# A change to a kernel

A Trainium2 kernel in raw Bass. Each change is traced through the code before it is run; then its result is given, and at the end why.

## The inputs

From the reference program:

~~~python
D_MODEL = 1024
BATCH = 1
SEQ = 256
DEPTH = 1
HEAD_DIM = 64
MOBA_HEADS = 8
MOBA_BLOCK = 256
MOBA_TOPK = 3
MOBA_Q_CHUNK = 16
SWA_Q_HEADS = 8
SWA_KV_HEADS = 2
SWA_WINDOW = 128
MEM_LEN = 256
XATTN_HEADS = 4
XATTN_HEAD_DIM = 128
N_GROUPS = 4
EXPERTS_PER_GROUP = 8
EXPERT_TOPK = 2
D_EXPERT = 256
RMS_EPS = 1e-6
NEG = -1e30
MOBA_WIDTH = MOBA_HEADS * HEAD_DIM
SWA_Q_WIDTH = SWA_Q_HEADS * HEAD_DIM
SWA_KV_WIDTH = SWA_KV_HEADS * HEAD_DIM
IN_SPLITS = (MOBA_WIDTH, MOBA_WIDTH, MOBA_WIDTH,
             SWA_Q_WIDTH, SWA_KV_WIDTH, SWA_KV_WIDTH,
             D_MODEL, D_MODEL)
IN_WIDTH = sum(IN_SPLITS)
kernel_name = "hybrid_moba_swa_gated_hiermoe"
_drawn_inputs = setup_inputs
def setup_inputs(seed: int = 0) -> dict:
    key = jax.random.key(seed)
    ks = jax.random.split(key, 24)
    L, D = DEPTH, D_MODEL
    f32 = jnp.float32
    nrm = lambda k, shape, fan_in: jax.random.normal(k, shape, f32) * (fan_in ** -0.5)
    gain = lambda k, shape: 1.0 + 0.02 * jax.random.normal(k, shape, f32)
    return {
        "x": jax.random.normal(ks[0], (BATCH, SEQ, D), f32),
        "mem": jax.random.normal(ks[1], (BATCH, MEM_LEN, D), f32),
        "mix_norm_g": gain(ks[2], (L, D)),
        "w_in": nrm(ks[3], (L, D, IN_WIDTH), D),
        "moba_out_w": nrm(ks[4], (L, MOBA_WIDTH, D), MOBA_WIDTH),
        "swa_out_w": nrm(ks[5], (L, SWA_Q_WIDTH, D), SWA_Q_WIDTH),
        "swa_sinks": 0.5 * jax.random.normal(ks[6], (L, SWA_Q_HEADS), f32),
        "mix_out_w": nrm(ks[7], (L, D, D), D),
        "xattn_norm_g": gain(ks[8], (L, D)),
        "mem_norm_g": gain(ks[9], (L, D)),
        "xattn_wq": nrm(ks[10], (L, D, XATTN_HEADS * XATTN_HEAD_DIM), D),
        "xattn_wkv": nrm(ks[11], (L, D, 2 * XATTN_HEADS * XATTN_HEAD_DIM), D),
        "xattn_wo": nrm(ks[12], (L, XATTN_HEADS * XATTN_HEAD_DIM, D), XATTN_HEADS * XATTN_HEAD_DIM),
        "ffn_norm_g": gain(ks[13], (L, D)),
        "router_group_w": nrm(ks[14], (L, D, N_GROUPS), D),
        "router_group_b": 0.01 * jax.random.normal(ks[15], (L, N_GROUPS), f32),
        "router_expert_w": nrm(ks[16], (L, D, N_GROUPS * EXPERTS_PER_GROUP), D),
        "router_expert_b": 0.01 * jax.random.normal(ks[17], (L, N_GROUPS * EXPERTS_PER_GROUP), f32),
        "expert_w_gate": nrm(ks[18], (L, N_GROUPS, EXPERTS_PER_GROUP, D, D_EXPERT), D),
        "expert_w_up": nrm(ks[19], (L, N_GROUPS, EXPERTS_PER_GROUP, D, D_EXPERT), D),
        "expert_w_down": nrm(ks[20], (L, N_GROUPS, EXPERTS_PER_GROUP, D_EXPERT, D), D_EXPERT),
        "final_norm_g": gain(ks[21], (D,)),
    }
def setup_inputs(seed=0):
    import zlib
    import numpy as np
    out = dict(_drawn_inputs(seed))
    spreads = {}
    factors = {'xattn_norm_g': 8.0,
     'mem_norm_g': 8.0,
     'router_group_b': 200.0,
     'router_expert_b': 42.488,
     'final_norm_g': 20.814,
     'ffn_norm_g': 8.0}
    for name, (base, spread) in spreads.items():
        noise = np.random.default_rng([zlib.crc32(name.encode()), seed]).standard_normal(out[name].shape)
        drawn = base * np.exp(spread * noise) if base else spread * noise
        out[name] = __import__('jax').numpy.asarray(drawn.astype(out[name].dtype))
    for name, factor in factors.items():
        out[name] = (out[name] * factor).astype(out[name].dtype)
    return out
~~~

## The kernel

This version passes the check below. Parts that the changes do not touch are left out, as marked.

~~~python
from contextlib import ExitStack
import concourse.bass as bass
from concourse import mybir
P = 128
def hybrid_layer(nc, x, mem, mix_norm_g, w_in, moba_out_w, swa_out_w, swa_sinks, mix_out_w, xattn_norm_g,
                 mem_norm_g, xattn_wq, xattn_wkv, xattn_wo, ffn_norm_g, router_group_w, router_group_b,
                 router_expert_w, router_expert_b, expert_w_gate, expert_w_up, expert_w_down,
                 final_norm_g, out):
    F32, F32R = mybir.dt.float32, mybir.dt.float32r
    I32, U32 = mybir.dt.int32, mybir.dt.uint32
    ALU, ACT, AX = mybir.AluOpType, mybir.ActivationFunctionType, mybir.AxisListType
    T, D = x.shape[1], x.shape[2]
    TT, KD = T // P, D // P
# ... lines 14 to 20 stand in the diff
    KF = FE // P
    WIN = 32
    QE = P // WIN
    QUADS = NE // QE
    ROUNDS = T // WIN
    EPS, NEG, BIG = 1e-6, -1e30, -3e38
    UNLISTED = 1000
    CW = 256
    HK = 4
    SK = T + WINDOW
    win = w_in[0].rearrange("(k p) n -> p k n", p=P)
    wkv = xattn_wkv[0].rearrange("(k p) n -> p k n", p=P)
    wq = xattn_wq[0].rearrange("(k p) n -> p k n", p=P)
    wmix = mix_out_w[0].rearrange("(k p) n -> p k n", p=P)
    wa = moba_out_w[0].rearrange("(k p) n -> p k n", p=P)
    wb = swa_out_w[0].rearrange("(k p) n -> p k n", p=P)
    wo = xattn_wo[0].rearrange("(k p) n -> p k n", p=P)
    def both_halves(w, col):
# ... lines 39 to 61 left out
    NW, NS = 3, 3
    GU_CHUNKS, MOE_CHUNKS = KD, KD + KF * 2
    BODY_QUADS = 4
    BODIES, BODY_CHUNKS = QUADS // BODY_QUADS, BODY_QUADS * MOE_CHUNKS
    SLOTS = 24
    LAST_QUAD = BODY_QUADS - 1
# ... lines 68 to 82 left out
    with ctx:
# ... lines 84 to 163 left out
        fin_rows = sb("fin_rows", [P, TT, D], F32, slot_at[0])
# ... lines 165 to 193 left out
        ident = sb("ident", [P, P], F32)
# ... lines 195 to 198 left out
        mean_sq = sb("mean_sq", [P, 4 + 1, TT, 2], F32)
        mean_eps, rnorm = (sb(n, [P, 4 + 1, TT], F32) for n in ("mean_eps", "rnorm"))
# ... lines 201 to 213 left out
        PJ, SC, PT, PO = ([ctx.enter_context(nc.psum_tensor(f"{n}{i}", [P, 512], F32)) for i in range(2)]
                          for n in ("proj", "score", "probt", "attno"))
        LOGIT, LISTED, COUNTS = SC[0], SC[1], PT[0]
        ACC = ((PO[0], PJ[1]), (PO[1], PT[1]))
        HID_T, SEL_T = PT[0][:, 0:KF * P], SC[1][:, 0:T]
        NT_BANKS = (PT[0], PT[1], SC[0], SC[1])
        NT_BANKS3 = (SC[0], SC[1], PT[1], PO[1])
        def sem(name):
            return ctx.enter_context(nc.semaphore(name))
        x_in = [sem(f"x_in{t}") for t in range(TT)]
# ... lines 224 to 226 left out
        w_in_sem = [sem(f"w_loaded{i}") for i in range(NW)]
# ... lines 228 to 235 left out
        sq_done, ms_done, rs_done, xn_done, row_ps, row_set = (
            sem(n) for n in ("sq_done", "ms_done", "rs_done", "xn_done", "row_ps", "row_set"))
# ... lines 238 to 240 left out
                             "mix_hi", "mix_lo"))
        sig_done, mg_part, mg_sum, mg_hi, mg_lo = (
            sem(n) for n in ("sig_done", "mg_part", "mg_sum", "mg_hi", "mg_lo"))
        xscale_set = sem("xscale_set")
        xs_ps, xs_max, xs_exp, xs_inv, xs_norm, xpt_ps, xpt_act, xpt_dve, xpv_ps, ox_hi, ox_lo = (
            sem(n) for n in ("xs_ps", "xs_max", "xs_exp", "xs_inv", "xs_norm", "xpt_ps", "xpt_act", "xpt_dve",
                             "xpv_ps", "ox_hi", "ox_lo"))
        h3_act, h3_dve, r_ew, r_weight, r_posm, r_slots, w_step, logits_ps = (
            sem(n) for n in ("h3_act", "h3_dve", "r_ew", "r_weight", "r_posm", "r_slots", "w_step", "logits_ps"))
        r_step, r_top, r_exp, r_mask, pos_ps, trips_set = (
            sem(n) for n in ("r_step", "r_top", "r_exp", "r_mask", "pos_ps", "trips_set"))
        sel_made, gather_ps, moe_x_sb, selT_ps, selT_sb, chunk_used, silu_done, hid_done = (
            sem(n) for n in ("sel_made", "gather_ps", "moe_x_sb", "selT_ps", "selT_sb", "chunk_used",
                             "silu_done", "hid_done"))
        hidT_ps, hidT_sb, y_act, y_dve, y0_ps = (
            sem(n) for n in ("hidT_ps", "hidT_sb", "y_act", "y_dve", "y0_ps"))
        slots_moved = sem("slots_moved")
        xg_done, res_copied = sem("xg_done"), sem("res_copied")
# ... lines 259 to 265 stand in the diff
        STEPS = HEADS + 3
        FIRST_UNDER = 6
        XS_BANKS = (SC[0], SC[1], PO[0], PO[1])
        UNITS = 2 * PAIRS
        def s_max_count(j):
            return 2 * min(j + 1, PAIRS) + 4 * max(j + 1 - PAIRS, 0)
        def s_exp_count(j):
            return 4 * min(j + 1, PAIRS) + 5 * max(j + 1 - PAIRS, 0)
        @block.sync
        def _(sp):
            def load_half(g):
                if g >= NW:
                    sp.wait_ge(lo_done, g - NW + 1)
                sp.dma_start(w_raw[:, g % NW], halves[g]).then_inc(w_in_sem[g % NW], 16)
            def load_whole(i, body):
                q, c = divmod(i, MOE_CHUNKS)
                s, e0 = slot_of_chunk(i), (body * BODY_QUADS + q) * QE
                if c < GU_CHUNKS:
# ... lines 284 to 287 left out
                sp.dma_start(slots[s][:].unsqueeze(1), src).then_inc(moe_in[s], 16)
            def load_half_rows(c, s, e0, arrived):
                kh, e = divmod(c, QE)
                dst = slots[s][:].rearrange("p (j n) -> p j n", j=2)
                sp.dma_start(dst[:, 0:1], wg_v[kh, :, e0 + e:e0 + e + 1, :]).then_inc(arrived, 16)
                sp.dma_start(dst[:, 1:2], wu_v[kh, :, e0 + e:e0 + e + 1, :]).then_inc(arrived, 16)
            def load_down_pair(c, s, e0, arrived):
                kt, pair = divmod(c - GU_CHUNKS, 2)
                dst = slots[s][:].rearrange("p (e d) -> p e d", e=2)
                for i in range(2):
                    e = e0 + 2 * pair + i
                    sp.dma_start(dst[:, i:i + 1], wd_v[kt, :, e:e + 1, :]).then_inc(arrived, 16)
            def load_first(i):
                if i >= MOE_CHUNKS:
                    load_whole(i, 0)
                elif i < GU_CHUNKS:
                    load_half_rows(i, i, 0, first_in[i])
                else:
                    load_down_pair(i, i, 0, first_in[i])
            def load_last(c):
                s, e0 = slot_of_chunk(LAST_QUAD * MOE_CHUNKS + c), NE - QE
                if c < GU_CHUNKS:
                    load_half_rows(c, s, e0, last_in[c])
                elif c < GU_CHUNKS + 2:
                    load_down_pair(c, s, e0, last_in[c])
                else:
                    half = c - GU_CHUNKS - 2
                    sp.dma_start(slots[s][:].rearrange("p (e d) -> p e d", e=QE),
                                 wd_v[1, :, e0:e0 + QE, half * 512:(half + 1) * 512]).then_inc(last_in[c], 16)
            for t in range(TT):
# ... lines 318 to 325 stand in the diff
            sp.dma_start(wr[:, :, NG:NG + NE], router_expert_w[0].rearrange("(k p) n -> p k n", p=P))\
                .then_inc(wr_in, 16)
            prefetched = 0
            for g in range(NW, NH):
                load_half(g)
                if g >= 12 and g % 3 == 0 and prefetched < 8:
                    load_first(prefetched)
                    prefetched += 1
                if g == 2 * at["merge"] + 2:
                    sp.wait_ge(pv_ps, UNITS)
                    load_first(8)
                if g in (2 * at["kx"] + 4, 2 * at["kx"] + 6):
                    sp.wait_ge(mg_lo, 4)
                    load_first(9 + (g - 2 * at["kx"] - 4) // 2)
                if g in (2 * V1 + 3, 2 * V1 + 4):
                    sp.wait_ge(half_done, 2 * last["qx"] + 2)
                    load_first(11 + g - 2 * V1 - 3)
            assert prefetched == 8
            sp.wait_ge(half_done, 2 * V1 + 2)
            load_first(13)
            load_first(14)
            sp.wait_ge(xpt_ps, XH)
            load_first(15)
            sp.wait_ge(lo_done, NH)
            load_first(16)
            load_first(17)
            for b in range(NS):
                sp.wait_ge(half_done, NH - NS + b + 1)
                load_first(18 + b)
            sp.wait_ge(logits_ps, 1)
            load_first(21)
            load_first(22)
            sp.wait_ge(xg_done, 2 * TT)
            sp.wait_ge(res_copied, 1)
            load_first(23)
            LAST = LAST_QUAD * MOE_CHUNKS
            for i in range(SLOTS, LAST):
                sp.wait_ge(chunk_used, user_before(i))
                load_whole(i, 0)
            sp.wait_ge(trips_set, 1)
            turns = sp.value_load(trips[0:1, 0:1], min_val=BODIES - 1, max_val=BODIES * ROUNDS - 1)
            with sp.Fori(0, turns) as turn:
                for i in range(LAST, LAST + BODY_CHUNKS):
                    sp.wait_ge(chunk_used, turn * BODY_CHUNKS + user_before(i))
                    load_whole(i % BODY_CHUNKS, (turn + i // BODY_CHUNKS) % BODIES)
            for c in range(MOE_CHUNKS):
                sp.wait_ge(chunk_used, turns * BODY_CHUNKS + user_before(LAST + c))
                load_last(c)
# ... lines 374 to 384 stand in the diff
            pool.memset(ident[:], 0.0).then_inc(c_misc, 1)
            pool.memset(mean_sq[:], 0.0)
            pool.memset(ones[:], 1.0).then_inc(c_ones, 1)
            pool.wait_ge(c_misc, 1)
            pool.affine_select(out=ident[:], in_=ident[:], compare_op=ALU.not_equal, fill=1.0, base=0,
                               pattern=[[-1, P]], channel_multiplier=1).then_inc(c_ident, 1)
            pool.memset(mhalf[:], -0.5).then_inc(c_misc, 1)
            for kind in range(2):
                pool.iota(dist[:, kind, 0:P], [[1, P]], base=0, channel_multiplier=-1,
                          allow_small_or_imprecise_dtypes=True).then_inc(c_misc, 1)
                pool.iota(dist[:, kind, P:SK], [[1, T]], base=-P, channel_multiplier=-1,
                          allow_small_or_imprecise_dtypes=True).then_inc(c_misc, 1)
            pool.wait_ge(c_misc, 6)
            for kind in range(2):
                pool.affine_select(out=dist[:, kind, 0:P], in_=dist[:, kind, 0:P], compare_op=ALU.is_ge,
                                   fill=NEG, base=0, pattern=[[-1, P]], channel_multiplier=1).then_inc(c_misc, 1)
                pool.affine_select(out=dist[:, kind, P:SK], in_=dist[:, kind, P:SK], compare_op=ALU.is_ge,
                                   fill=NEG, base=P, pattern=[[-1, T]], channel_multiplier=1).then_inc(c_misc, 1)
# ... lines 403 to 415 left out
            def inverse_root(n):
                for t in range(TT):
                    pool.wait_ge(ms_done, 2 * n + t + 1)
                    pool.tensor_tensor(rnorm[:, n, t:t + 1], mean_eps[:, n, t:t + 1], mhalf[:, 0:1], ALU.pow)\
                        .then_inc(rs_done, 1)
            inverse_root(0)
            pool.wait_ge(c_gain, 2)
            pool.wait_ge(wr_in, 32)
            pool.tensor_tensor(wrg[:], wr[:], gains[:, X3_NORM].unsqueeze(2).broadcast_to([P, KD, NG + NE]),
                               ALU.mult).then_inc(c_misc, 1)
            inverse_root(MEM_NORM)
            for j in range(UNITS):
                pool.wait_ge(s_inv, j + 1)
                for tt in range(TT):
                    cols = slice(0, P) if tt == 0 else slice(P, SK)
                    for hh in range(2):
                        i = 2 * tt + hh
                        pool.tensor_scalar(scores[:, j % 2, hh, cols], scores[:, j % 2, hh, cols],
                                           rinv[:, j % 2, i:i + 1], 1.0, ALU.mult, ALU.mult).then_inc(s_norm, 1)
            inverse_root(X2_NORM)
            for h in range(XH):
                pool.wait_ge(xs_inv, h + 1)
                for tt in range(TT):
                    pool.tensor_scalar(xprob[:, h, tt], xprob[:, h, tt], xinv[:, h, tt:tt + 1], 1.0,
                                       ALU.mult, ALU.mult).then_inc(xs_norm, 1)
            inverse_root(X3_NORM)
            written = 0
            def then(op):
                nonlocal written
                op.then_inc(w_step, 1)
                written += 1
                pool.wait_ge(w_step, written)
            pool.wait_ge(r_ew, 1)
            for t in range(TT):
                pool.tensor_scalar(wfirst[:, t], iota_e[:], e_idf[:, t, 0:1], ew[:, 0, t:t + 1], ALU.is_equal,
                                   ALU.mult).then_inc(w_step, 1)
                written += 1
# ... lines 453 to 459 stand in the diff
            for i, g in enumerate((mem_norm_g, xattn_norm_g, ffn_norm_g)):
                act.dma_start(g_rows[i * KD:(i + 1) * KD, :], g[0].rearrange("(k p) -> k p", p=P)).then_inc(gain_in, 16)
            act.wait_ge(c_misc, 2)
            act.wait_ge(c_ones, 1)
            act.activation(xscale[:, 0:1], mhalf[:, 0:1], ACT.Square)
            act.dma_start(sink_row[:], swa_sinks).then_inc(small_in, 16)
            act.dma_start(br[:, 0:NG], router_group_b).then_inc(small_in, 16)
            act.dma_start(br[:, NG:NG + NE], router_expert_b).then_inc(small_in, 16)
            def squares(n, src, t, half, junk=xn):
                cols = slice(half * 512, (half + 1) * 512)
                act.activation(junk[:, t, cols], src, ACT.Square, scale=float(D) ** -0.5,
                               accum_out=mean_sq[:, n, t, half:half + 1]).then_inc(sq_done, 1)
            def whole_squares(n, rows, t):
                act.activation(xn[:, t], rows[:, t], ACT.Square, scale=float(D) ** -0.5,
                               accum_out=mean_sq[:, n, t, 0:1]).then_inc(sq_done, 1)
            def row_squares(n, rows, t, half):
                act.activation(PO[0][:], rows[:, t, half * 512:(half + 1) * 512], ACT.Square, scale=float(D) ** -0.5,
                               accum_out=mean_sq[:, n, t, half:half + 1]).then_inc(sq_done, 1)
                act.wait_ge(sq_done, 5 + 4 * (n - X2_NORM) + 2 * half + t)
            def unit_hi(n, hi, u):
                act.wait_ge(nt_ps, 4 * n + u + 1)
                for i in range(2):
                    k = 2 * u + i
                    op = act.activation(hi[:, k], NT_BANKS[u][:, i * T:(i + 1) * T], ACT.Copy,
                                        scale=gains[:, n, k:k + 1])
                op.then_inc(nt_hi, 1)
            def split_hi(g):
                if g >= NH:
                    return
                act.wait_ge(w_in_sem[g % NW], 16 * (g // NW + 1))
# ... lines 490 to 492 left out
            def evacuate(c):
                k, i, src = kinds[c], kinds[:c].count(kinds[c]), PJ[c % 2]
                two = src[:].rearrange("p (a n) -> p a n", a=2)
                act.wait_ge(half_done, 2 * c + 2)
                if k == "va":
                    for t in range(TT):
                        act.wait_ge(rs_done, t + 1)
                        op = act.activation(va[:, t, i * CW:(i + 1) * CW], src[:, t * CW:(t + 1) * CW], ACT.Copy,
                                            scale=rnorm[:, 0, t:t + 1])
# ... lines 502 to 508 left out
            def exponentials(j):
                b = j % 2
                act.wait_ge(s_max, s_max_count(j))
                for tt in range(TT):
                    cols = slice(0, P) if tt == 0 else slice(P, SK)
                    for hh in range(2):
                        i = 2 * tt + hh
                        act.activation(scores[:, b, hh, cols], scores[:, b, hh, cols], ACT.Exp,
# ... lines 517 to 519 left out
            def prob_out(j):
# ... lines 521 to 523 left out
                for hh in range(2):
                    act.activation(probT[:, hh], PT[hh][:, 0:SK], ACT.Copy).then_inc(pt_sb, 1)
# ... lines 526 to 528 left out
            act.wait_ge(x_in[0], 16)
# ... lines 530 to 535 left out
            act.wait_ge(w_in_sem[0], 16)
            act.activation(w_hi[0][:, 2:4], w_raw[:, 0, 2:4], ACT.Copy).then_inc(hi_done, 1)
            act.wait_ge(w_in_sem[1], 16)
# ... lines 539 to 542 left out
            act.wait_ge(x_in[1], 16)
            whole_squares(0, xres, 1)
            for c in range(FIRST_UNDER):
# ... lines 546 to 549 left out
                if c == 0:
                    act.wait_ge(mem_in, 16)
                    act.wait_ge(sq_done, TT)
                    for t in range(TT):
                        whole_squares(MEM_NORM, mem_raw, t)
# ... lines 555 to 569 left out
            for u in range(4):
                unit_hi(MEM_NORM, memT_hi, u)
# ... lines 572 to 594 left out
            for m in range(4):
                step(at["mix"] + m)
                if m:
                    unit_hi(X2_NORM, h2T_hi, m - 1)
            step(last["kx"])
            unit_hi(X2_NORM, h2T_hi, 3)
# ... lines 601 to 603 left out
            for half in range(2):
                for t in range(TT):
                    row_squares(X2_NORM, xres, t, half)
# ... lines 607 to 609 left out
            def xexponentials(h):
                act.wait_ge(xs_max, 2 * h + 2)
                for tt in range(TT):
                    act.activation(xprob[:, h, tt], XS_BANKS[h][:, tt * T:(tt + 1) * T], ACT.Exp,
                                   scale=xscale[:, tt:tt + 1], bias=xnmax[:, h, tt:tt + 1],
# ... lines 615 to 625 left out
            for h in range(XH):
                if h % 2 == 0:
# ... lines 628 to 630 left out
                    act.activation(xpT[:, 0], PT[0][:], ACT.Copy).then_inc(xpt_act, 1)
# ... lines 632 to 636 left out
            def h3_out(u):
                act.wait_ge(nt_ps, 4 * X3_NORM + u + 1)
# ... lines 639 to 642 left out
            for t in range(TT):
                row_squares(X3_NORM, xres, t, 0)
            h3_out(2)
            act.wait_ge(ev_dve, evac_count(NC - 1))
            for t in range(TT):
                row_squares(X3_NORM, xres, t, 1)
            for t in range(TT):
                act.wait_ge(rs_done, 2 * X3_NORM + t + 1)
                for h in range(2):
                    runs = slice(h * RUN, (h + 1) * RUN)
                    src = xres[:, t].rearrange("p (q r) -> p r q", r=KD)[:, runs]
                    dst = xg[:, t].rearrange("p (r q) -> p r q", r=KD)[:, runs]
                    act.activation(dst, src, ACT.Copy, scale=rnorm[:, X3_NORM, t:t + 1]).then_inc(xg_done, 1)
# ... lines 656 to 659 left out
            for t in range(TT):
                act.activation(e2[:, t:t + 1], e_top[:, t, 1:2], ACT.Exp, bias=e_neg[:, t:t + 1]).then_inc(r_exp, 1)
            def expert_quad(n):
                act.wait_ge(chunk_used, n * MOE_CHUNKS + GU_CHUNKS)
                act.activation(hid[:], PJ[0][:, 0:FE], ACT.Silu).then_inc(silu_done, 1)
                act.wait_ge(hidT_ps, n + 1)
                act.activation(hidT[:], HID_T.rearrange("p (k s) -> p k s", k=KF), ACT.Copy).then_inc(hidT_sb, 1)
                act.wait_ge(y0_ps, n + 1)
                act.activation(y0_sb[:], SC[0][:], ACT.Copy).then_inc(y_act, 1)
            for q in range(LAST_QUAD):
                expert_quad(q)
            act.wait_ge(trips_set, 1)
            turns = act.value_load(trips[0:1, 0:1], min_val=BODIES - 1, max_val=BODIES * ROUNDS - 1)
            with act.Fori(0, turns) as turn:
                for q in range(LAST_QUAD, LAST_QUAD + BODY_QUADS):
                    expert_quad(turn * BODY_QUADS + q)
            expert_quad(turns * BODY_QUADS + LAST_QUAD)
# ... lines 677 to 688 stand in the diff
                dve.wait_ge(sq_done, sq_count(n, t))
                dve.tensor_scalar(mean_eps[:, n, t:t + 1], mean_sq[:, n, t, 0:1], mean_sq[:, n, t, 1:2], EPS,
                                  ALU.add, ALU.add).then_inc(ms_done, 1)
            def normalise(n, src, tiles=range(TT)):
                for t in range(TT):
                    means(n, t)
                for t in tiles:
                    dve.wait_ge(rs_done, 2 * n + t + 1)
                    dve.tensor_scalar(xn[:, t], src[:, t], rnorm[:, n, t:t + 1], None, ALU.mult).then_inc(xn_done, 1)
            def unit_lo(n, hi, lo, u):
                dve.wait_ge(nt_hi, 4 * n + u + 1)
                for i in range(2):
                    k = 2 * u + i
                    op = dve.scalar_tensor_tensor(out=lo[:, k], in0=NT_BANKS[u][:, i * T:(i + 1) * T],
                                                  scalar=gains[:, n, k:k + 1], in1=hi[:, k].bitcast(F32),
                                                  op0=ALU.mult, op1=ALU.subtract)
                op.then_inc(nt_lo, 1)
# ... lines 706 to 711 left out
            def bias_and_max(j):
# ... lines 713 to 716 left out
                for hh in range(2):
                    h = 2 * (j % PAIRS) + hh
                    dve.scalar_tensor_tensor(out=scores[:, b, hh], in0=dist[:, int(swa)], scalar=2.0 ** -(h + 1),
                                             in1=SC[hh][:, 0:SK], op0=ALU.mult, op1=ALU.add).then_inc(s_bias, 1)
                dve.wait_ge(s_bias, 2 * j + 2)
                for tt in range(TT):
                    cols = slice(0, P) if tt == 0 else slice(P, SK)
                    dve.tensor_reduce(nmax[:, b, tt], scores[:, b, :, cols], axis=AX.X, op=ALU.max,
                                      negate=True).then_inc(s_max, 1)
                if swa:
# ... lines 727 to 732 left out
                    dve.tensor_tensor(sink_arg[:, b].rearrange("p (t h) -> p t h", t=2), nmax[:, b],
                                      sinks[:, h:h + 2].unsqueeze(1).broadcast_to([P, 2, 2]), ALU.add)\
                        .then_inc(s_max, 1)
            sunk = [0]
            def inverse_sums(j):
                b = j % 2
                dve.wait_ge(s_exp, s_exp_count(j))
                if j >= PAIRS:
                    dve.tensor_tensor(rsum[:, b], rsum[:, b], sink_exp[:, b], ALU.add).then_inc(c_sink, 1)
# ... lines 742 to 748 left out
            def evacuate(c):
                k, i, src = kinds[c], kinds[:c].count(kinds[c]), PJ[c % 2]
# ... lines 751 to 758 left out
                elif k == "kvb":
# ... lines 760 to 763 left out
                    for t in range(TT):
                        op = dve.tensor_scalar(vb[:, t], src[:, T + t * P:T + (t + 1) * P], rnorm[:, 0, t:t + 1], None,
# ... lines 766 to 771 left out
            def part_lo(g, part):
                cols = slice(2 * part, 2 * part + 2)
                dve.wait_ge((hi_part, hi_done)[part], g + 1)
                dve.tensor_tensor(w_lo[g][:, cols], w_raw[:, g, cols], w_hi[g][:, cols].bitcast(F32), ALU.subtract)\
# ... lines 776 to 785 left out
            for t in range(TT):
                means(0, t)
            for c in range(FIRST_UNDER):
# ... lines 789 to 803 left out
                if c == 1:
                    normalise(MEM_NORM, mem_raw)
# ... lines 806 to 819 left out
            for u in range(4):
                unit_lo(MEM_NORM, memT_hi, memT_lo, u)
# ... lines 822 to 825 left out
            for m in range(4):
# ... lines 827 to 831 left out
                dve.tensor_tensor(ga, ga, PJ[c % 2][:].rearrange("p (a n) -> p a n", a=2), ALU.mult)\
# ... lines 833 to 837 left out
                dve.tensor_tensor(gb, gb, PT[c % 2][:].rearrange("p (a n) -> p a n", a=2), ALU.mult)\
# ... lines 839 to 841 left out
                dve.tensor_tensor(ga, ga, gb, ALU.add).then_inc(mg_sum, 1)
            def add_residual(src, col):
                dst = xres[:, :, col:col + CW]
                dve.tensor_tensor(dst, dst, src[:].rearrange("p (t n) -> p t n", t=TT), ALU.add).then_inc(ev_dve, 1)
# ... lines 846 to 851 left out
            for c in range(at["mix"], last["mix"] + 1):
                step(c)
                dve.wait_ge(half_done, 2 * c + 2)
                add_residual(PJ[c % 2], (c - at["mix"]) * CW)
                if c > at["mix"]:
                    unit_lo(X2_NORM, h2T_hi, h2T_lo, c - at["mix"] - 1)
            step(last["kx"])
            unit_lo(X2_NORM, h2T_hi, h2T_lo, 3)
            step(at["vx"])
            for t in range(TT):
                means(X2_NORM, t)
            step(at["qx"])
            dve.wait_ge(rs_done, 2 * (X2_NORM + 1))
            dve.tensor_scalar(xscale[:], rnorm[:, X2_NORM], XSCALE, None, ALU.mult).then_inc(xscale_set, 1)
# ... lines 866 to 891 left out
            for h in range(XH):
                if h % 2:
# ... lines 894 to 896 left out
                    dve.tensor_copy(xpT[:, 1], PT[1][:]).then_inc(xpt_dve, 1)
# ... lines 898 to 903 left out
            def h3_out(u):
                dve.wait_ge(nt_ps, 4 * X3_NORM + u + 1)
                dve.tensor_copy(h3T[u][:], NT_BANKS3[u][:].rearrange("p (k q) -> p k q", k=2))\
                    .then_inc(h3_dve, 1)
            for m in range(4):
                c, half = at["xo"] + m // 2, m % 2
                dve.wait_ge(half_done, 2 * c + half + 1)
                add_residual((PT if half else PJ)[c % 2], m * CW)
# ... lines 912 to 914 left out
            for t in range(TT):
                means(X3_NORM, t)
# ... lines 917 to 927 left out
            dve.wait_ge(rs_done, 2 * (X3_NORM + 1))
            dve.wait_ge(logits_ps, 1)
            for t in range(TT):
                mark([t], dve.scalar_tensor_tensor(out=g_log[:, t, 0:NG], in0=LOGIT[:, t * 64:t * 64 + NG],
                                                   scalar=rnorm[:, X3_NORM, t:t + 1], in1=br_all[:, 0:NG],
                                                   op0=ALU.mult, op1=ALU.add))
# ... lines 934 to 936 left out
            for t in range(TT):
                dve.scalar_tensor_tensor(out=logit[:, t], in0=LOGIT[:, t * 64 + NG:t * 64 + NG + NE],
                                         scalar=rnorm[:, X3_NORM, t:t + 1], in1=br_all[:, NG:NG + NE],
                                         op0=ALU.mult, op1=ALU.add)
# ... lines 941 to 949 left out
            mark(both_tiles, dve.scalar_tensor_tensor(out=e_log[:],
                                                      in0=other[:].unsqueeze(3).broadcast_to([P, TT, NG, EPG]),
                                                      scalar=BIG, in1=logit[:].rearrange("p t (g e) -> p t g e", g=NG),
                                                      op0=ALU.mult, op1=ALU.add))
# ... lines 954 to 966 left out
            dve.tensor_tensor(both[:], picked[:, :, 0], picked[:, :, 1], ALU.add).then_inc(r_mask, 1)
# ... lines 968 to 971 left out
            dve.scalar_tensor_tensor(out=posm[:], in0=LISTED[:, 0:TT * NE].rearrange("p (t e) -> p t e", t=TT),
                                     scalar=float(UNLISTED), in1=both[:].bitcast(F32), op0=ALU.add, op1=ALU.mult)\
# ... lines 974 to 979 left out
            one_hots(slice(0, QE))
# ... lines 981 to 986 left out
            mark(both_tiles, dve.tensor_reduce(nover[:], over[:, 0:ROUNDS - 1], axis=AX.X, op=ALU.add))
            after(both_tiles)
            dve.tensor_scalar(trips[:], nover[:], float(BODIES), float(BODIES - 1), ALU.mult, ALU.add).then_inc(trips_set, 1)
            dve.wait_ge(r_exp, 2 * TT)
            mark(both_tiles, dve.scalar_tensor_tensor(out=den[:], in0=e2[:], scalar=1.0, in1=g_sum[:], op0=ALU.add,
# ... lines 992 to 998 left out
            def expert_quad(n, experts, next_experts=None):
                for u in range(4):
                    pair = slice(u % 2 * 2, u % 2 * 2 + 2)
# ... lines 1002 to 1009 left out
                dve.tensor_scalar(posm[:, :, experts], posm[:, :, experts], -float(WIN), None, ALU.add)\
# ... lines 1011 to 1013 left out
                dve.tensor_tensor(hid[:], hid[:], PJ[0][:, FE:2 * FE], ALU.mult).then_inc(hid_done, 1)
# ... lines 1015 to 1018 left out
                dve.wait_ge(chunk_used, n * MOE_CHUNKS + MOE_CHUNKS)
                dve.tensor_copy(y1_sb[:], SC[1][:]).then_inc(y_dve, 1)
            def experts_of(q, body=0):
                return bass.ds(body * (BODY_QUADS * QE) + q * QE, QE)
            for q in range(LAST_QUAD):
                expert_quad(q, experts_of(q), experts_of(q + 1))
            dve.wait_ge(trips_set, 1)
            turns = dve.value_load(trips[0:1, 0:1], min_val=BODIES - 1, max_val=BODIES * ROUNDS - 1)
            with dve.Fori(0, turns) as turn:
                body, next_body = turn % BODIES, (turn + 1) % BODIES
                expert_quad(turn * BODY_QUADS + LAST_QUAD, experts_of(LAST_QUAD, body), experts_of(0, next_body))
                for q in range(LAST_QUAD):
                    expert_quad(turn * BODY_QUADS + (BODY_QUADS + q), experts_of(q, next_body),
                                experts_of(q + 1, next_body))
            expert_quad(turns * BODY_QUADS + LAST_QUAD, experts_of(LAST_QUAD, BODIES - 1))
            dve.wait_ge(fin_in, 16)
            for t in range(TT):
                dve.wait_ge(sq_done, sq_count(X3_NORM, TT - 1) + t + 1)
# ... lines 1037 to 1046 stand in the diff
            def transpose_unit(banks, src, u, t):
                for i in range(2):
                    k = 2 * u + i
                    op = pe.transpose(banks[u][:, i * T + t * P:i * T + (t + 1) * P], src[:, t, k * P:(k + 1) * P],
                                      ident[:])
                return op
            def transpose_normalised(ready):
                for units in ((0, 1), (2, 3)):
                    for t in range(TT):
                        pe.wait_ge(*ready[t])
                        for u in units:
                            op = transpose_unit(NT_BANKS, xn, u, t)
                            if t == TT - 1:
                                op.then_inc(nt_ps, 1)
            def transpose_residual(banks, u, added_count):
                pe.wait_ge(ev_dve, added_count)
                for t in range(TT):
                    op = transpose_unit(banks, xres, u, t)
# ... lines 1065 to 1069 left out
            def half_chunk(g, hi, lo, ready=None, before=0, tiles=1):
# ... lines 1071 to 1073 left out
                ps = PT[c % 2] if own and h else PJ[c % 2]
                if h == 0 and c >= 2:
                    pe.wait_ge(ev_dve if kinds[c - 2] in ON_DVE else ev_act, evac_count(c - 2))
                if g == 2 * at["merge"] + 1:
                    pe.wait_ge(nt_lo, 4 * MEM_NORM + 2)
# ... lines 1079 to 1101 left out
            def pair_scores(j):
# ... lines 1103 to 1107 left out
                for tt in range(TT):
                    for hh in range(2):
                        rows = slice(hh * HD, (hh + 1) * HD)
# ... lines 1111 to 1116 left out
            def pair_transposes(j):
# ... lines 1118 to 1120 left out
                for hh in range(2):
                    for i in range(3):
                        cols = slice(i * P, (i + 1) * P)
                        op = pe.transpose(PT[hh][:, cols], scores[:, j % 2, hh, cols], ident[:])
                op.then_inc(pt_ps, 1)
            def pair_values(j):
                swa, i = divmod(j, PAIRS)
                if swa:
                    pe.wait_ge(ev_dve, evac_count(at["kvb"]))
                else:
                    pe.wait_ge(ev_act, evac_count(at["va"] + i // 2))
                pe.wait_ge(pt_sb, 2 * j + 2)
                if j >= 2:
                    pe.wait_ge(mix_lo, j - 1)
                for tt, kt, cols in ((0, 0, slice(0, P)), (1, 0, slice(P, 2 * P)), (1, 1, slice(2 * P, SK))):
                    for hh in range(2):
                        h = 2 * i + hh
                        v = vb[:, kt, (h // 4) * HD:(h // 4 + 1) * HD] if swa else va[:, kt, h * HD:(h + 1) * HD]
                        op = pe.matmul(PO[j % 2][hh * HD:(hh + 1) * HD, tt * P:(tt + 1) * P], v, probT[:, hh, cols],
# ... lines 1140 to 1149 stand in the diff
                pe.wait_ge(x_in[t], 16)
                for u in range(4):
# ... lines 1152 to 1158 stand in the diff
                else:
                    half_chunk(g, hT_hi, hT_lo)
                if g == 2:
                    consts = PO[0][:, P:]
                    pe.wait_ge(c_gain, 1)
                    pe.wait_ge(gain_in, 48)
                    pe.transpose(consts[:, 0:3 * KD], g_rows[:], ident[0:3 * KD, 0:3 * KD])
                    consts = consts[:, 3 * KD:]
                    pe.wait_ge(c_ones, 1)
                    pe.wait_ge(small_in, 48)
                    pe.matmul(consts[:, 0:HEADS], ones[0:1, :], sink_row[:], start=True, stop=True)
                    pe.matmul(consts[:, HEADS:HEADS + NG + NE], ones[0:1, :], br[:], start=True, stop=True)
                    pe.wait_ge(rs_done, TT)
                    for t in range(TT):
                        op = pe.matmul(PO[1][:, T + t * P:T + (t + 1) * P],
                                       rnorm[:, 0, t:t + 1].broadcast_to([P, P]), ident[:], start=True, stop=True)
                    op.then_inc(row_ps, 1)
# ... lines 1176 to 1202 left out
            chunk(at["qx"], h2T_hi, h2T_lo, nt_lo, 4 * X2_NORM, 2)
# ... lines 1204 to 1216 left out
            def x_transposes(h):
                pe.wait_ge(xs_norm, 2 * h + 2)
                for mt in range(2):
                    for tt in range(TT):
                        op = pe.transpose(PT[h % 2][:, mt * T + tt * P:mt * T + (tt + 1) * P],
                                          xprob[:, h, tt, mt * P:(mt + 1) * P], ident[:])
# ... lines 1223 to 1261 left out
            def copy_residual(half):
                for t in range(TT):
                    op = pe.matmul(ACC[t][half][:], ident[:], xres[:, t, half * 512:(half + 1) * 512], start=True,
                                   stop=True)
                return op
            pe.wait_ge(sq_done, sq_count(X3_NORM, TT - 1))
# ... lines 1268 to 1272 left out
            pe.matmul(LISTED[:, 0:2 * NE], below_r[:], flat, start=True, stop=False, skip_group_check=True)
            pe.matmul(LISTED[:, NE:2 * NE], ones_r[:], both[:, 0], start=False, stop=True, skip_group_check=True)\
                .then_inc(pos_ps, 1)
            pe.matmul(COUNTS[:, 0:NE], ones_r[:], both[:, 0], start=True, stop=False)
            pe.matmul(COUNTS[:, 0:NE], ones_r[:], both[:, 1], start=False, stop=True).then_inc(pos_ps, 1)
            def gather(half):
                for k in range(half * 4, half * 4 + 4):
                    for t in range(TT):
                        op = pe.matmul(SC[k // 2 % 2][:, (k % 2) * P:(k % 2 + 1) * P], xg[:, t, k * P:(k + 1) * P],
                                       sel[:, t].rearrange("p e s -> p (e s)"), start=t == 0, stop=t == TT - 1)
                    if k % 2 == 1:
                        op.then_inc(gather_ps, 1)
            pe.wait_ge(xg_done, 2 * TT)
            pe.wait_ge(sel_made, 1)
            gather(0)
            def gate_up_by_halves(q, n, arrived):
                for k in range(KD):
                    kh, r = divmod(k, RUN)
# ... lines 1291 to 1296 stand in the diff
                        pe.wait_ge(moe_x_sb, n * 4 + k // 2 + 1)
                    for e in range(QE):
                        s = slot_of_chunk(q * MOE_CHUNKS + kh * QE + e)
                        both_w = slots[s][:].rearrange("p (j r f) -> p r j f", j=2, r=RUN)[:, r]
                        op = pe.matmul(PJ[0][e * WIN:(e + 1) * WIN, :].rearrange("p (j f) -> p j f", j=2),
                                       moe_x[:, k % 4, e * WIN:(e + 1) * WIN], both_w,
                                       start=k == 0, stop=k == KD - 1)
                        if r == RUN - 1:
                            op.then_inc(chunk_used, 1)
            def gate_up_whole(q, n, body):
                for c in range(GU_CHUNKS):
                    i = q * MOE_CHUNKS + c
                    pe.wait_ge(moe_in[slot_of_chunk(i)], landed(i, body))
                for k in range(KD):
                    if k == KD // 2:
                        gather(1)
                    if k % 2 == 0:
                        pe.wait_ge(moe_x_sb, n * 4 + k // 2 + 1)
                    for e in range(QE):
                        pair = slot_pairs[slot_of_chunk(q * MOE_CHUNKS + 2 * e) // 2]
                        op = pe.matmul(PJ[0][e * WIN:(e + 1) * WIN, :].rearrange("p (j f) -> p j f", j=2),
# ... lines 1318 to 1322 left out
            def transposes(n, hid_columns):
                pe.wait_ge(sel_made, n * 2 + 2)
                for t in range(TT):
                    op = pe.transpose(SEL_T[:, t * P:(t + 1) * P], sel[:, t].rearrange("p e s -> p (e s)"), ident[:])
                op.then_inc(selT_ps, 1)
                pe.wait_ge(hid_done, n + 1)
                for k in range(KF):
                    op = pe.transpose(HID_T[:, k * P:(k + 1) * P], hid_columns[:, k], ident[:])
# ... lines 1331 to 1352 left out
            def down_columns(half):
                s = slot_of_chunk(LAST_QUAD * MOE_CHUNKS + GU_CHUNKS + 2 + half)
# ... lines 1355 to 1359 left out
            def back_to_tokens(t, half):
                pe.matmul(ACC[t][half][:], selwT[:, t * P:(t + 1) * P], (y0_sb, y1_sb)[half][:], start=False,
# ... lines 1362 to 1398 left out
            def last_quad(n):
                gate_up_by_halves(LAST_QUAD, n, last_in)
# ... lines 1401 to 1404 left out
                down_pairs(LAST_QUAD, 0, 0)
                pe.wait_ge(selT_sb, n + 1)
                down_pairs(LAST_QUAD, 1, 0)
# ... lines 1408 to 1418 left out
            for q in range(1, LAST_QUAD):
# ... lines 1420 to 1422 left out
            with pe.Fori(0, turns) as turn:
                whole_quad(LAST_QUAD, turn * BODY_QUADS + LAST_QUAD, turn)
                for q in range(LAST_QUAD):
                    whole_quad(q, turn * BODY_QUADS + (BODY_QUADS + q), turn + 1)
            last_quad(turns * BODY_QUADS + LAST_QUAD)
# ... lines 1428 to 1449 left out
~~~

## The check

Each version is built for the chip and then run in the instruction-level simulator with its race detector on. The run must end, and the outputs must be finite and agree with the reference within bounds. A version can fail by a data race, a semaphore race, a deadlock, NaN or inf, wrong values, a read of memory that it has not written, or a refusal by the build. The simulator fills memory that was never written with NaN and refuses most reads of bytes that still belong to an earlier tile.

## Change 1, to the kernel above

~~~diff
--- before.py
+++ after.py
@@ -14,7 +14,7 @@
     HD, HEADS, WINDOW = 64, 8, 128
     PAIRS = HEADS // 2
     XH = 4
-    WARM = (6, 0, 4)
+    WARM = (5, 0, 5)
     XSCALE = float(P) ** -0.5
     NG, EPG = expert_w_gate.shape[1], expert_w_gate.shape[2]
     NE, FE = NG * EPG, expert_w_gate.shape[4]
@@ -259,7 +259,7 @@
         back_ps = [[sem(f"back_ps{t}{half}") for half in range(2)] for t in range(TT)]
         fin_xg, fin_act, fin_dve, out_done = (sem(n) for n in ("fin_xg", "fin_act", "fin_dve", "out_done"))
         block = ctx.enter_context(nc.Block())
-        MEM_NORM, X2_NORM, X3_NORM = 1, 2, 3
+        MEM_NORM, X2_NORM, X3_NORM, FINAL_NORM = 1, 2, 3, 4
         V1 = last["vx"]
         def sq_count(n, t):
             return 2 * n + t + 1 if n in (0, MEM_NORM) else 4 + 4 * (n - X2_NORM) + 3 + t
@@ -318,8 +318,10 @@
                 sp.dma_start(xres[:, t], x[0, t * P:(t + 1) * P, :]).then_inc(x_in[t], 16)
             sp.dma_start(w_raw[:, 0, 0:2], halves[0][:, 0:2]).then_inc(w_first_in, 16)
             sp.dma_start(w_raw[:, 0, 2:4], halves[0][:, 2:4]).then_inc(w_in_sem[0], 16)
+            sp.wait_ge(x_in[1], 16)
             for g in range(1, NW):
                 load_half(g)
+            sp.wait_ge(w_in_sem[0], 16)
             sp.dma_start(gains_moe[:], ffn_norm_g[0].rearrange("(p h r) -> p h r", p=P, r=RUN)).then_inc(gm_in, 16)
             sp.dma_start(mem_raw[:], mem[0].rearrange("(t p) d -> p t d", p=P)).then_inc(mem_in, 16)
             sp.dma_start(wr[:, :, 0:NG], router_group_w[0].rearrange("(k p) n -> p k n", p=P)).then_inc(wr_in, 16)
@@ -374,11 +376,10 @@
             sp.wait_ge(chunk_used, turns * BODY_CHUNKS + LAST)
             sp.dma_start(fin_g[:], final_norm_g.rearrange("(a n) -> a n", a=1).broadcast_to([P, D]))\
                 .then_inc(fin_in, 16)
-            for t in range(TT):
-                for half, scaled in ((1, fin_dve), (0, fin_act)):
-                    cols = slice(half * 512, (half + 1) * 512)
-                    sp.wait_ge(scaled, t + 1)
-                    sp.dma_start(out[0, t * P:(t + 1) * P, cols], fin_rows[:, t, cols]).then_inc(out_done, 16)
+            for t, half in ((0, 1), (0, 0), (1, 1)):
+                cols = slice(half * 512, (half + 1) * 512)
+                sp.wait_ge(fin_dve if half else fin_act, t + 1)
+                sp.dma_start(out[0, t * P:(t + 1) * P, cols], fin_rows[:, t, cols]).then_inc(out_done, 16)
             sp.wait_ge(out_done, 16 * 2 * TT)
         @block.gpsimd
         def _(pool):
@@ -453,7 +454,16 @@
                 then(pool.tensor_scalar(wboth[:, t], iota_e[:], e_idf[:, t, 1:2], ew[:, 1, t:t + 1], ALU.is_equal,
                                         ALU.mult))
                 pool.tensor_tensor(wboth[:, t], wboth[:, t], wfirst[:, t], ALU.add).then_inc(r_weight, 1)
-            inverse_root(4)
+            squares_before = sq_count(X3_NORM, TT - 1)
+            for t in range(TT):
+                pool.wait_ge(sq_done, squares_before + t + 1)
+                pool.tensor_scalar(mean_eps[:, FINAL_NORM, t:t + 1], mean_sq[:, FINAL_NORM, t, 0:1], EPS, None, ALU.add)\
+                    .then_inc(ms_done, 1)
+            for t in range(TT):
+                pool.wait_ge(ms_done, 2 * FINAL_NORM + t + 1)
+                pool.wait_ge(sq_done, squares_before + TT + t + 1)
+                pool.tensor_scalar(rnorm[:, FINAL_NORM, t:t + 1], mean_sq[:, FINAL_NORM, t, 1:2],
+                                   mean_eps[:, FINAL_NORM, t:t + 1], -0.5, ALU.add, ALU.pow).then_inc(rs_done, 1)
         @block.scalar
         def _(act):
             act.dma_start(g_first[:], mix_norm_g[0].rearrange("(k p) -> k p", p=P)).then_inc(first_gain_in, 16)
@@ -677,12 +687,14 @@
             for half in range(2):
                 for t in range(TT):
                     act.wait_ge(back_ps[t][half], turns * BODY_QUADS + BODY_QUADS)
-                    squares(4, ACC[t][half][:], t, half, fin_rows)
+                    squares(FINAL_NORM, ACC[t][half][:], t, half, fin_rows)
             for t in range(TT):
                 act.wait_ge(fin_xg, t + 1)
-                act.wait_ge(rs_done, 2 * 4 + t + 1)
+                act.wait_ge(rs_done, 2 * FINAL_NORM + t + 1)
                 act.activation(fin_rows[:, t, 0:512], fin_half[:, t], ACT.Copy,
-                               scale=rnorm[:, 4, t:t + 1]).then_inc(fin_act, 1)
+                               scale=rnorm[:, FINAL_NORM, t:t + 1]).then_inc(fin_act, 1)
+            act.wait_ge(fin_act, TT)
+            act.dma_start(out[0, P:T, 0:512], fin_rows[:, 1, 0:512]).then_inc(out_done, 16)
         @block.vector
         def _(dve):
             def means(n, t):
@@ -1037,10 +1049,8 @@
                 dve.tensor_tensor(fin_half[:, t], ACC[t][0][:],
                                   fin_g[:, 0:512], ALU.mult).then_inc(fin_xg, 1)
             for t in range(TT):
-                means(4, t)
-            for t in range(TT):
-                dve.wait_ge(rs_done, 2 * 4 + t + 1)
-                dve.scalar_tensor_tensor(out=fin_rows[:, t, 512:], in0=ACC[t][1][:], scalar=rnorm[:, 4, t:t + 1],
+                dve.wait_ge(rs_done, 2 * FINAL_NORM + t + 1)
+                dve.scalar_tensor_tensor(out=fin_rows[:, t, 512:], in0=ACC[t][1][:], scalar=rnorm[:, FINAL_NORM, t:t + 1],
                                          in1=fin_g[:, 512:], op0=ALU.mult, op1=ALU.mult).then_inc(fin_dve, 1)
         @block.tensor
         def _(pe):
@@ -1140,10 +1150,10 @@
                                        start=kt == 0, stop=kt == tt)
                 op.then_inc(pv_ps, 1)
             pe.wait_ge(c_ident, 1)
-            def warm(times):
+            def warm(bank, times):
                 for _ in range(times):
-                    pe.matmul(PJ[1][:, 0:P], ident[:], ident[:], start=True, stop=True)
-            warm(WARM[0])
+                    pe.matmul(bank[:, 0:P], ident[:], ident[:], start=True, stop=True)
+            warm(PJ[1], WARM[0])
             pe.wait_ge(first_gain_in, 16)
             pe.transpose(PO[0][:, 0:KD], g_first[:], ident[0:KD, 0:KD]).then_inc(c_gain_ps, 1)
             for t in range(TT):
@@ -1152,7 +1162,7 @@
                     op = transpose_unit(NT_BANKS, xres, u, t)
                     if t == TT - 1:
                         op.then_inc(nt_ps, 1)
-                warm(WARM[1 + t])
+                warm(PJ[1], WARM[1 + t])
             for g in range(2 * FIRST_UNDER):
                 if g < 2:
                     half_chunk(g, hT_hi, hT_lo, nt_lo, 0, 2)
@@ -1291,6 +1301,8 @@
                     if r == 0:
                         if kh == 1:
                             gather(1)
+                            if q == LAST_QUAD:
+                                warm(PT[0], 10)
                         for e in range(QE):
                             pe.wait_ge(arrived[kh * QE + e], 32)
                     if k % 2 == 0:
~~~

### Trace

1. Hunks in order.
 - `WARM` goes from (6,0,4) to (5,0,5): counts of dummy matmuls into PJ[1].
 - `FINAL_NORM = 4` is a new name for the literal 4.
 - SP gains waits on `x_in[1]` and `w_in_sem[0]` during the first loads.
 - SP now issues three output DMAs instead of four.
 - Pool replaces `inverse_root(4)` with two loops touching `mean_sq`, `mean_eps`, `rnorm`, `sq_done`, `ms_done`, `rs_done`.
 - ACT renames 4 and issues the fourth output DMA behind `fin_act`.
 - DVE drops `means(4, t)`.
 - PE's `warm` takes a bank, and ten warm matmuls into PT[0] enter the last quad.

2. WARM. TT = 256/128 = 2, so indices 0, 1 and 2 are used: 5, 0 and 5 matmuls into PJ[1][:, 0:128], each `start=True, stop=True`. Does any reader or later group see them? PJ[1] is next used by chunk c=1, whose projection has its own starting matmul, and PE writes land in program order. The operand `ident` is awaited with `pe.wait_ge(c_ident, 1)`. Only the counts move, by one. Closed.

3. SP start. `sp.wait_ge(x_in[1], 16)` is met by the x load for t=1, already issued by SP itself, so it cannot block on anything later. `sp.wait_ge(w_in_sem[0], 16)` comes after `load_half(1)` and `load_half(2)`, which increment `w_in_sem[1]` and `w_in_sem[2]`. The only earlier increment of `w_in_sem[0]` is the `halves[0][:, 2:4]` load, worth 16. The next one is `load_half(3)`, issued later. Thus the wait means exactly that load. Could the delay close a cycle? `mem_raw`, `wr` and `gains_moe` loads only come later, and neither wait depends on a consumer. Closed.

4. Output DMAs. SP's tuples are (0,1), waiting on `fin_dve` 1; (0,0), waiting on `fin_act` 1; and (1,1), waiting on `fin_dve` 2. ACT sends `out[0, P:T, 0:512]`, which is rows 128..255, columns 0..511, the missing (1,0) piece. Source `fin_rows[:, 1, 0:512]` is [128, 512], as is the destination. ACT waits `fin_act >= TT` = 2 before issuing, so its own write has completed. `out_done` receives 4 × 16 = 64 and SP waits 16·2·2 = 64. Could two queues on one semaphore satisfy it early? The Trainium skill's DMA page warns of partial counts when two DMAs share a semaphore, but 64 is the full sum and is reached only when all four have landed. No intermediate value is awaited. The four destinations are disjoint. Closed.

5. Counts of `sq_done`. `sq_count(X3_NORM, 1)` = 4 + 4·1 + 3 + 1 = 12. The earlier increments are 2 (first norm) + 2 (memory) + 4 (X2) + 4 (X3) = 12. The final squares loop is `for half` outside `for t`: 13 is (half 0, t 0), 14 is (0,1), 15 is (1,0), 16 is (1,1). Pool's first loop waits 13 and 14 and reads `mean_sq[:, 4, t, 0:1]`: exactly half 0 of t. Its second loop waits 12 + 2 + t + 1 = 15 and 16 and reads `[.., t, 1:2]`: half 1 of t. While pool reads half 0, ACT writes other elements. The allocation `[P, 4 + 1, TT, 2]` holds index 4. Closed.

6. `ms_done`. DVE gives 2 each for norms 0..3, making 8. Pool's new adds give 9 and 10, and pool waits 9 and 10. Is there a mix of increments from two engines? In `inverse_root(X3_NORM)` pool already waited for 8, so every DVE increment precedes pool's first, and DVE no longer increments after that. A wait for 9 can be met only with pool's t=0 add done. This also orders pool's read of `mean_eps`. Closed.

7. Arithmetic and operands. `mean_eps` = ms0 + EPS; then (ms1 + `mean_eps`)^(-0.5). This equals the former (ms0 + ms1 + EPS)^(-0.5). All operands lie in SBUF, so GpSimd reaches them; the second scalar is an immediate beside a [P,1] pointer scalar. `ALU.pow` was already used by pool in `inverse_root`, in a tensor-tensor form; pool also already uses `tensor_scalar` with a pointer and two operations. The Trainium skill does not say whether pow in this form is refused; the printed code gives no ground for a refusal. `rs_done` gets 9 and 10, matching `2 * FINAL_NORM + t + 1`.

8. Removed DVE waits. `means(4, t)` carried waits for both squares. Does DVE now read a PSUM bank while ACT reads it? For t=0 DVE reads ACC[0][1] = PJ[1] after `rs_done` 9, which follows `sq_done` 15, ACT's square of PJ[1]. ACT may still be on ACC[1][1] = PT[1], another bank. For t=1, `rs_done` 10 follows `sq_done` 16. The junk output of squares goes to `fin_rows[:, t, 512:]` too, and DVE's write there follows the same chain. ACT's own rewrite of the 0:512 half waits `rs_done`, later than its square at 13 or 14. `fin_half` reads PO[0] and PO[1] after 13 and 14, as before. PE's last writes precede the squares through `back_ps`. Closed.

9. Warm into PT[0]. It fires for q == 3, r == 0, kh == 1, so k = 4, once, after `gather(1)`, which writes SC banks. PT[0] also holds COUNTS, HID_T and earlier uses. Who might still read it? ACT copies HID_T of the previous quad to `hidT` and increments `hidT_sb`. The down matmuls that consume `hidT` on PE are in omitted lines 1331-1352; without a wait on that copy they would themselves race, so by k=4 of the last quad PE is past it. DVE's COUNTS read belongs to the routing stage, before the quads. ACC is PO[0], PJ[1], PO[1], PT[1], so no open accumulation sits in PT[0]; the open gate/up group is in PJ[0].

10. After the warm matmuls, `transposes` writes HID_T at columns 0:256 of PT[0] with PE transposes, in issue order after them, and ACT reads only after `hidT_ps` n+1. `ident` is its own buffer and the same quad's transposes still use it. The matmul writes 128 fp32 columns, within one bank. No stale warm value reaches a reader. Closed.

11. Weighing. No access lacks an ordering and no wait lacks its increments. The riskiest new accesses are PT[0] in the last quad, closed by the `hidT` dependency of the preceding down matmuls, and pool's add-pow operand form, whose acceptance is inferred. The forecast is a pass.

Verdict before the run: it passes the check (chance of passing: 87 in 100).

### Result

The version was refused by the build.

~~~text
AssertionError: tensor_scalar on nc.gpsimd: op0=add and op1=pow must each be one of bypass, add, subtract, mult, max, min, is_equal, is_gt, is_ge, is_le, is_lt, the Pool engine's TENSOR_SCALAR op set (neuron-cc: NCC_IXCG966 "Instruction engine check failed (Pool)"; a bit-vector op pair is a Vector-engine-only form there, NCC_IBIR766). not_equal and the bit-vector ops run on nc.vector.tensor_scalar; divide, pow, mod and abs_max on neither engine's tensor_scalar
  line 1458, in kernel: hybrid_layer(nc, *args)
  line 384, in hybrid_layer: @block.gpsimd
  line 465, in _: pool.tensor_scalar(rnorm[:, FINAL_NORM, t:t + 1], mean_sq[:, FINAL_NORM, t, 1:2],
~~~

## Why change 1 failed

Another version passed the same check. Against the failing version:

~~~diff
--- before.py
+++ after.py
@@ -454,16 +454,7 @@
                 then(pool.tensor_scalar(wboth[:, t], iota_e[:], e_idf[:, t, 1:2], ew[:, 1, t:t + 1], ALU.is_equal,
                                         ALU.mult))
                 pool.tensor_tensor(wboth[:, t], wboth[:, t], wfirst[:, t], ALU.add).then_inc(r_weight, 1)
-            squares_before = sq_count(X3_NORM, TT - 1)
-            for t in range(TT):
-                pool.wait_ge(sq_done, squares_before + t + 1)
-                pool.tensor_scalar(mean_eps[:, FINAL_NORM, t:t + 1], mean_sq[:, FINAL_NORM, t, 0:1], EPS, None, ALU.add)\
-                    .then_inc(ms_done, 1)
-            for t in range(TT):
-                pool.wait_ge(ms_done, 2 * FINAL_NORM + t + 1)
-                pool.wait_ge(sq_done, squares_before + TT + t + 1)
-                pool.tensor_scalar(rnorm[:, FINAL_NORM, t:t + 1], mean_sq[:, FINAL_NORM, t, 1:2],
-                                   mean_eps[:, FINAL_NORM, t:t + 1], -0.5, ALU.add, ALU.pow).then_inc(rs_done, 1)
+            inverse_root(FINAL_NORM)
         @block.scalar
         def _(act):
             act.dma_start(g_first[:], mix_norm_g[0].rearrange("(k p) -> k p", p=P)).then_inc(first_gain_in, 16)
@@ -1048,6 +1039,8 @@
                 dve.wait_ge(sq_done, sq_count(X3_NORM, TT - 1) + t + 1)
                 dve.tensor_tensor(fin_half[:, t], ACC[t][0][:],
                                   fin_g[:, 0:512], ALU.mult).then_inc(fin_xg, 1)
+            for t in range(TT):
+                means(FINAL_NORM, t)
             for t in range(TT):
                 dve.wait_ge(rs_done, 2 * FINAL_NORM + t + 1)
                 dve.scalar_tensor_tensor(out=fin_rows[:, t, 512:], in0=ACC[t][1][:], scalar=rnorm[:, FINAL_NORM, t:t + 1],
~~~

The message objects to the operator pair of one instruction on the Pool engine. The final norm's new line is `pool.tensor_scalar(rnorm[:, FINAL_NORM, t:t + 1], mean_sq[:, FINAL_NORM, t, 1:2], mean_eps[:, FINAL_NORM, t:t + 1], -0.5, ALU.add, ALU.pow)`. The rule that decides the case comes from the message: on `nc.gpsimd`, op0 and op1 of `tensor_scalar` must each be one of bypass, add, subtract, mult, max, min and five comparisons. `ALU.add` is in that set and `ALU.pow` is not, so the build stops at the first such instruction, for t = 0. The message also says pow is on neither engine's `tensor_scalar`, so the same form on the Vector engine would not help.

The repair's first hunk deletes both new Pool loops and calls `inverse_root(FINAL_NORM)`, whose pow is `pool.tensor_tensor(rnorm[:, n, t:t + 1], mean_eps[:, n, t:t + 1], mhalf[:, 0:1], ALU.pow)`, a form the passing kernel already builds with. The second hunk puts `means(FINAL_NORM, t)` back on the Vector engine, which forms the sum with two adds and raises `ms_done` for that call to wait on. This cures the fault: no `tensor_scalar` with pow remains.

On a chip. The build refuses this version, so no program exists and nothing reaches a chip.

The trace in hindsight. Step 7 went wrong. It reached the faulty line and named its risk, "whether pow in this form is refused", then closed it with "the printed code gives no ground for a refusal". It took `tensor_tensor` with `ALU.pow` and `tensor_scalar` with other operators as together admitting `tensor_scalar` with pow. Each instruction has its own operator set. Step 11 then called acceptance "inferred" and still forecast a pass.

The printed code gave a hint, though no proof. `inverse_root` raises to a constant power by reading a tensor, `mhalf`, which `pool.memset(mhalf[:], -0.5)` fills with one constant. A scalar exponent of -0.5 would have been simpler, so the detour was a reason to doubt the scalar form.

The counts of steps 5 and 6 hold: `sq_done` stands at 12 before the final squares, and Pool's two adds bring `ms_done` to 9 and 10. These orderings and the PT[0] argument of step 9 were never tried in this version, since the build stopped first: not run. The passing version keeps the ten warm matmuls.

To carry over. When a change moves an operator such as `ALU.pow` from `tensor_tensor` into Pool's `tensor_scalar`, check that operator against that instruction's own set on that engine. A kernel that feeds a constant through a filled tensor, as `mhalf` does, is a hint that the scalar form may not exist.
